# A change to a kernel

A Trainium2 kernel in Tile. Each change is traced through the code before it is run; then its result is given, and at the end why.

## The inputs

From the reference program:

~~~python
D_MODEL = 1024
BATCH = 1
SEQ = 512
DEPTH = 2
N_MIXERS = 4
D_FF = 2816
NORM_EPS = 1e-6
N_SUBLAYERS = 3
N_ADA = 3 * N_SUBLAYERS
POOL_WINDOWS = (2, 4, 8, 16)
POOL_GROUP = D_MODEL // len(POOL_WINDOWS)
POOL_MAX_W = max(POOL_WINDOWS)
FOX_HEADS = 16
FOX_HEAD_DIM = D_MODEL // FOX_HEADS
FOX_BLOCK = 128
S5_GROUP = 16
S5_GROUPS = D_MODEL // S5_GROUP
S5_STATE = 64
S5_DT_MIN = 1e-3
S5_DT_MAX = 1e-1
CONV_WIDTH = 3
LAYERS_PER_MIXER = tuple(len(range(m, DEPTH, N_MIXERS)) for m in range(N_MIXERS))
HEAD_DIM = 64
A_HEADS = 8
B_HEADS = 4
DILATED_CONFIGS = ((128, 1), (512, 4), (2048, 16))
MAX_WINDOW = 2048
Q_BLOCK = 128
A_WIDTH = A_HEADS * HEAD_DIM
B_QK_WIDTH = B_HEADS * 2 * HEAD_DIM
B_V_WIDTH = B_HEADS * 2 * HEAD_DIM
ATTN_IN = 3 * A_WIDTH + 2 * B_QK_WIDTH + B_V_WIDTH
ATTN_OUT = A_WIDTH + B_V_WIDTH
ATTN_SPLITS = (A_WIDTH, 2 * A_WIDTH, 3 * A_WIDTH, 3 * A_WIDTH + B_QK_WIDTH, 3 * A_WIDTH + 2 * B_QK_WIDTH)
LRU_WIDTH = D_MODEL
LRU_BLOCKS = 8
def setup_inputs(seed=0):
    out = dict(first_inputs(seed))
    for name, value in second_inputs(seed + 1).items():
        if name != "x":
            out[name + "_2"] = value
    return out
def setup_inputs(seed=0):
    import zlib
    import numpy as np
    out = dict(_drawn_inputs(seed))
    spreads = {}
    factors = {'norm_g': 3.893,
     'pool_scale': 3.228,
     'fox_q_gain': 8.0,
     'fox_k_gain': 8.0,
     'attn_norm_2': 3.626,
     'a_q_norm_2': 32.708,
     'a_k_norm_2': 40.372,
     'b_q_norm_2': 7.292,
     'b_k_norm_2': 7.352,
     'b_sub_norm_2': 157.857,
     'b_lam_q1_2': 32.448,
     'b_lam_k1_2': 200.0,
     'rec_norm_2': 20.439,
     'rec_conv_b_2': 13.783,
     'rec_gate_a_b_2': 58.646,
     'rec_gate_x_b_2': 57.278,
     'ffn_norm_2': 18.45,
     'ffn_conv_b_2': 31.924}
    for name, (base, spread) in spreads.items():
        noise = np.random.default_rng([zlib.crc32(name.encode()), seed]).standard_normal(out[name].shape)
        drawn = base * np.exp(spread * noise) if base else spread * noise
        out[name] = __import__('jax').numpy.asarray(drawn.astype(out[name].dtype))
    for name, factor in factors.items():
        out[name] = (out[name] * factor).astype(out[name].dtype)
    return out
~~~

## The kernel

This version passes the check below. Parts that the changes do not touch are left out, as marked.

~~~python
import math
import numpy as np
import concourse.bass as bass
from concourse import mybir
F32 = mybir.dt.float32
F32R = mybir.dt.float32r
BF16 = mybir.dt.bfloat16
I32 = mybir.dt.int32
AF = mybir.ActivationFunctionType
ALU = mybir.AluOpType
AX = mybir.AxisListType
P = 128
S = 512
NT = S // P
D = 1024
KD = D // P
# ... lines 17 to 20 left out
CH = 8
NCHUNK = 501 + 16
FULL = [(0, S)]
HALVES = [(0, 256), (256, 512)]
# ... lines 25 to 34 left out
NV = _o
def f32(ap):
    return ap.bitcast(F32)
class Net:
    def __init__(self, tc, ins, out, pools):
        self.tc, self.nc, self.i, self.out = tc, tc.nc, ins, out
        self.con, self.wp, self.act, self.sm, self.ps, self.dr = pools
        self.order = []
# ... lines 43 to 48 stand in the diff
        return f"{s}_{self.n}"
    def slot(self, dt=F32, w=512, s="a"):
        return self.act.tile([P, w], dt, tag="act", name=self.name(s))
    def ahead(self, tag):
        return self.act.tile([P, S], F32, tag=tag, name=self.name(tag), bufs=FBB)
    def small(self, w, s="s"):
        return self.sm.tile([P, w], F32, tag=f"sm{w}", name=self.name(s))
    def bank(self, tag, s="ps"):
        return self.ps.tile([P, 512], F32, tag=tag, name=self.name(s))
    def vec(self, name, k=0, n=1):
        o = VOFF[name] + k
        return self.vecs[:, o:o + n]
    def weight(self, *desc):
        nc = self.nc
# ... lines 63 to 69 stand in the diff
                nc.sync.dma_start(raw, self.i["wstream"][c])
                nc.scalar.activation(h, raw, AF.Copy)
                (nc.gpsimd if self.pool_subs else nc.vector).tensor_tensor(l, raw, f32(h), ALU.subtract)
            self.cur = (h, l)
            if self.ada_q:
                self.ada_tile(*self.ada_q.pop(0))
        self.order.append(desc)
        return self.cur[0][:, k * P:(k + 1) * P], self.cur[1][:, k * P:(k + 1) * P]
    def weight2(self, descs):
        for d in descs:
            self.weight(*d)
        k = (len(self.order) - 1) % CH - 1
        return self.cur[0][:, k * P:(k + 2) * P], self.cur[1][:, k * P:(k + 2) * P]
    def mm3(self, out, w, x, start, stop):
        mm = self.nc.tensor.matmul
        mm(out, w[0], x[0], start=start, stop=False)
        mm(out, w[0], x[1], start=False, stop=False)
        mm(out, w[1], x[0], start=False, stop=stop)
    def split(self, y, h, l, hbias=None):
        self.nc.scalar.activation(h, y, AF.Copy)
        self.nc.vector.tensor_tensor(l, y, f32(h), ALU.subtract)
    def ada_tile(self, l, s, comp, k):
        nc = self.nc
        col = (l * 9 + s * 3 + comp) * KD + k
        raw = self.wp.tile([P, D], F32, tag="raw", name=self.name("raw"), bufs=RAWB)
        nc.sync.dma_start(raw, self.i["ada_t"][l, ((s * 3 + comp) * KD + k) * P:((s * 3 + comp) * KD + k + 1) * P, :])
        init = self.vec("ada_b", col)
        for t in range(2):
            r = raw[:, t * 512:(t + 1) * 512]
            nc.vector.tensor_tensor_reduce(r, r, self.cond[t], 1.0, init, ALU.mult, ALU.add, self.mod[:, col:col + 1])
            init = self.mod[:, col:col + 1]
    def ada_need(self, l, s, comps):
        for comp in comps:
            for k in range(KD):
                self.ada_q.append((l, s, comp, k))
    def ada_flush(self):
        while self.ada_q:
            self.ada_tile(*self.ada_q.pop(0))
    def modcols(self, l, s, comp):
        o = (l * 9 + s * 3 + comp) * KD
        return self.mod[:, o:o + KD]
    def adaln_cols(self, l, s):
        a = self.small(KD, "ada_a")
        self.nc.vector.scalar_tensor_tensor(a, self.modcols(l, s, 1), 1.0, self.vec("norm_g", (l * 3 + s) * KD, KD),
                                            ALU.add, ALU.mult)
        return a, self.modcols(l, s, 0)
# ... lines 116 to 123 left out
    def rstd(self, ss, w, n):
        nc = self.nc
        v, y, t = self.small(w, "v"), self.small(w, "y"), self.small(w, "t")
        nc.vector.tensor_scalar(v, ss, 1.0 / n, EPS, ALU.mult, ALU.add)
        nc.vector.tensor_scalar(y.bitcast(I32), v.bitcast(I32), -0.5, 1597463007, ALU.mult, ALU.add)
        for _ in range(3):
            nc.vector.tensor_tensor(t, y, y, ALU.mult)
            nc.vector.scalar_tensor_tensor(t, t, -0.5, v, ALU.mult, ALU.mult)
            nc.vector.scalar_tensor_tensor(y, t, 1.5, y, ALU.add, ALU.mult)
        return y
    def square(self, m, t0, t1, late):
        nc = self.nc
        if m == 0:
            if t0 == 0:
                self.acc = self.slot(s="acc")
            nc.scalar.activation(self.acc[:, t0:t1], self.x[:, 0, t0:t1], AF.Square)
            return
        sq = self.slot(s="sq")
# ... lines 142 to 177 stand in the diff
        if coef is None:
            nc.vector.tensor_tensor(x, ps[:, t0:t1], x, ALU.add)
        else:
            nc.vector.scalar_tensor_tensor(x, ps[:, t0:t1], coef[:, m:m + 1], x, ALU.mult, ALU.add)
        if final == "norm":
# ... lines 183 to 230 stand in the diff
                h, lo = self.slot(F32R), self.slot(F32R)
                self.split(y, h, lo)
                hid.append((h, lo))
# ... lines 234 to 268 stand in the diff
        dm = df = 0.0
        k = 0
        for c, fn in main:
            fn()
            dm += c
            while k < len(fill) and df + 0.5 * fill[k][0] <= tf * dm / tm:
                df += fill[k][0]
                fill[k][1]()
                k += 1
# ... lines 278 to 292 stand in the diff
                mm(o, xh, wh, start=k == 0 and i % 2 == 0, stop=False)
                mm(o, xh, wl, start=False, stop=False)
# ... lines 295 to 301 stand in the diff
        mm = self.nc.tensor.matmul
        def half(b):
            st = {}
            def unit(k):
                if k == 0:
                    st["ps"] = self.bank("mm")
                ps = st["ps"]
                wh, wl = self.weight2(desc(k))
# ... lines 310 to 321 left out
    def qk_units(self, hn, desc, gq, gk, out):
# ... lines 323 to 336 left out
        def turn(b, g):
            t = self.bank("mm")
            for i in range(NT):
                c = (i % 2) * 256 + b * P
                nc.tensor.transpose(t[:, i * P:(i + 1) * P], raws[i // 2][:, c:c + P], self.ident)
            h, l = self.slot(F32R, s="qkh"), self.slot(F32R, s="qkl")
            nc.scalar.activation(h, t, AF.Identity, scale=g)
            nc.vector.scalar_tensor_tensor(l, t, g, f32(h), ALU.mult, ALU.subtract)
            out.append((h, l))
# ... lines 346 to 354 left out
    def score_units(self, qk, j, bias, masked, ps, nrs):
        nc = self.nc
        o = 64 * j
        def unit(i):
# ... lines 359 to 362 left out
            nmax, rs = nrs
# ... lines 364 to 377 left out
    def value_units(self, ps, v, o, first, last):
        nc = self.nc
        pts = {}
        def turn(j):
            if j == 0:
                first()
            t = self.bank("t", "pt")
            for i in range(j, NT):
                nc.tensor.transpose(t[:, (i - j) * P:(i - j + 1) * P], ps[i][:, j * P:(j + 1) * P], self.ident)
            pt = self.pack(pts, NT - 1 - j)
            n = (NT - j) * P
            (nc.vector.tensor_copy if j == PTD else nc.scalar.copy)(pt[:, :n], t[:, :n])
        def unit(i):
            for j in range(i + 1):
                nc.tensor.matmul(o(i), pts[NT - 1 - j][:, (i - j) * P:(i - j + 1) * P], v(j), start=j == 0, stop=j == i)
            if i == NT - 1:
                last()
        return ([(0.11 * (NT - j), lambda j=j: turn(j)) for j in range(NT)]
                + [(0.21 * (i + 1), lambda i=i: unit(i)) for i in range(NT)])
    def out_units(self, ot, outs):
        def unit():
            t = self.bank("t")
            for i in range(NT):
                self.nc.tensor.transpose(t[:, i * P:(i + 1) * P], ot[:, i * P:(i + 1) * P], self.ident)
            h, l = self.slot(F32R, s="oh"), self.slot(F32R, s="ol")
            self.nc.scalar.copy(h, t)
            self.nc.vector.tensor_tensor(l, t, f32(h), ALU.subtract)
            outs.append((h, l))
        return [(0.43, unit)]
    def plain_pair(self, qk, bias2, masked, v, ots):
        nc = self.nc
        st = {}
        heads = []
        for hh in range(2):
            ps, nrs = {}, []
# ... lines 413 to 417 left out
            def last(hh=hh):
# ... lines 419 to 424 left out
            heads.append((self.score_units(qk, hh, lambda i, hh=hh: bias2()[hh](i), masked, ps, nrs),
                          self.value_units(ps, lambda j, hh=hh: v(j, hh),
                                           lambda i, hh=hh: st["o"].rearrange("p (i h e)->p i h e", i=NT, h=2)[:, i, hh, :],
                                           first, last)))
        return heads
    def diff_head(self, qk, bias, v, nlam, lam_init, ots):
        nc = self.nc
        p0, p1, n0, n1 = {}, {}, [], []
        st = {}
# ... lines 434 to 442 left out
        def last():
            ot, sq = self.slot(s="ot"), self.slot(s="osq")
            o3, ot3 = (u.rearrange("p (i e)->p i e", i=NT) for u in (st["o"], ot))
            nc.vector.tensor_tensor(ot3, o3, st["rc"].unsqueeze(2).broadcast_to([P, NT, P]), ALU.mult)
            nc.gpsimd.tensor_tensor(sq, ot, ot, ALU.mult)
            ss = self.small(4, "oss")
            nc.vector.tensor_reduce(ss, sq.rearrange("p (i e)->p i e", i=NT), AX.X, ALU.add)
            r = self.rstd(ss, 4, 2 * 64)
            nc.vector.tensor_tensor(ot3, ot3, r.unsqueeze(2).broadcast_to([P, NT, P]), ALU.mult)
            nc.vector.scalar_tensor_tensor(ot3, ot3, 1.0 - lam_init, self.bsub.unsqueeze(1).broadcast_to([P, NT, P]),
                                           ALU.mult, ALU.mult)
# ... lines 454 to 480 stand in the diff
                more = units(2, range(n - 2)) + [turn(n - 2)] + [u for m in range(3) for u in units(m, [n - 2])]
            main = []
            for su, vu in heads[p]:
# ... lines 484 to 486 left out
                    order = [x for i in range(8) for x in ((su, i), (tv, i))]
                main += [l[i] for l, i in order if i < len(l)]
                tv = vu
# ... lines 490 to 508 stand in the diff
            z, e, mn = self.slot(), self.slot(), self.slot()
            nc.scalar.activation(z[:nh], pf[:nh], AF.Identity, bias=self.vec("fox_b_f")[:nh])
            nc.scalar.activation(e[:nh], z[:nh], AF.Abs)
            nc.scalar.activation(e[:nh], e[:nh], AF.Exp, scale=-1.0)
            nc.scalar.activation(e[:nh], e[:nh], AF.Ln, bias=1.0)
            nc.vector.tensor_scalar(mn[:nh], z[:nh], 0.0, None, ALU.min)
            nc.vector.tensor_tensor(e[:nh], e[:nh], mn[:nh], ALU.subtract)
            cum = self.slot(s="cum")
            nc.vector.tensor_tensor_scan(cum[:nh], self.ones[:nh].broadcast_to([nh, S]), e[:nh], 0.0, ALU.mult, ALU.add)
            st["cum"] = self.dr.tile([nh, S], F32, tag="cum", name=self.name("cumd"))
            nc.sync.dma_start(st["cum"], cum[:nh])
        def biases(p):
            if ("b", p) not in st:
                st["b", p] = []
                for head in (2 * p, 2 * p + 1):
                    b = self.ahead("fb")
# ... lines 525 to 545 stand in the diff
            if k == 0:
                pss[m] = self.bank("mm")
            self.mm3(pss[m], self.weight(*w, k, m), outs[k], k == 0, k == KD - 1)
        def rest(outs):
# ... lines 550 to 564 stand in the diff
            g = self.small(1, "gq")
            nc.vector.tensor_scalar(g, self.vec(f"{n}_q_norm_2"), 0.125, None, ALU.mult)
            gs[n] = (g, self.vec(f"{n}_k_norm_2"))
        lv = self.lamv
        ls = self.small(4, "lam")
        junk = self.slot()
        for t in range(2):
            nc.vector.tensor_tensor_reduce(junk[:, :64], lv[:, 128 * t:128 * t + 64], lv[:, 128 * t + 64:128 * t + 128],
                                           1.0, 0.0, ALU.mult, ALU.add, ls[:, t:t + 1])
        nc.scalar.activation(ls[:, :2], ls[:, :2], AF.Exp)
        nlam = self.small(1, "nlam")
        lam_init = 0.8 - 0.6 * math.exp(-0.3 * 0)
        nc.vector.tensor_tensor(nlam, ls[:, 1:2], ls[:, 0:1], ALU.subtract)
        nc.vector.tensor_scalar(nlam, nlam, -lam_init, None, ALU.add)
        st = {}
        def toep(h):
# ... lines 581 to 624 stand in the diff
                    self.conv_into(c, ps, "ffn_conv_w_2", l * 3 * 48, 48, 3, self.vec("ffn_conv_b_2", l * 48 + q), q)
                    cs.append(c)
                nc.scalar.activation(cs[0], cs[0], AF.Gelu_apprx_tanh)
                nc.vector.tensor_tensor(cs[0], cs[0], cs[1], ALU.mult)
                h, lo = self.slot(F32R), self.slot(F32R)
                self.split(cs[0], h, lo)
# ... lines 631 to 637 stand in the diff
        e, z, w, p, m = (self.small(KD, "sp") for _ in range(5))
        nc.scalar.activation(e, ap, AF.Abs)
        nc.scalar.activation(e, e, AF.Exp, scale=-1.0)
        nc.vector.tensor_scalar(z, e, 2.0, None, ALU.add)
# ... lines 642 to 644 left out
        nc.vector.tensor_scalar(p, w, 1.0 / 17, 1.0 / 15, ALU.mult, ALU.add)
        for q in (13, 11, 9, 7, 5, 3, 1):
            nc.vector.tensor_tensor(p, p, w, ALU.mult)
            nc.vector.tensor_scalar(p, p, 1.0 / q, None, ALU.add)
        nc.vector.scalar_tensor_tensor(p, z, 2.0, p, ALU.mult, ALU.mult)
        nc.vector.tensor_scalar(m, ap, -1.0, 0.0, ALU.mult, ALU.max)
# ... lines 651 to 688 stand in the diff
                nc.scalar.activation(a, ys[n], AF.Exp, scale=-1.0)
                last = nc.scalar.activation(ys[n], ys[n], AF.Tanh, scale=0.5)
                aa.append(a)
# ... lines 692 to 711 stand in the diff
        for k, t in enumerate(self.cond):
            nc.sync.dma_start(t, i["c"][:, k * 512:(k + 1) * 512].broadcast_to([P, 512]))
            nc.scalar.activation(t, t, AF.Silu)
        self.x = con.tile([P, KD, S], F32, name="xres")
# ... lines 716 to 719 left out
        self.ident = con.tile([P, P], F32, name="ident")
# ... lines 721 to 726 left out
        nc.vector.tensor_copy(self.ident16, self.ident)
        self.rcnt = con.tile([P, 16], F32, name="rcnt")
        nc.sync.dma_start(self.rcnt, i["rcnt"])
        self.lamv = con.tile([P, 256], F32, name="lamv")
        nc.sync.dma_start(self.lamv, i["lamv"].broadcast_to([P, 256]))
        self.bsub = con.tile([P, P], F32, name="bsub")
        nc.sync.dma_start(self.bsub, i["b_sub_norm"].broadcast_to([P, P]))
        self.mod = con.tile([P, 144], F32, name="mod")
        self.ones = con.tile([P, 1], F32, name="ones")
# ... lines 736 to 778 stand in the diff
            tc.tile_pool(name="act", bufs=ACTB) as act, \
            tc.tile_pool(name="sm", bufs=10) as sm, \
            tc.tile_pool(name="dr", bufs=1, space=bass.MemoryType.DRAM) as dr, \
            tc.tile_pool(name="pmm", bufs=MMB, space=bass.MemoryType.PSUM) as pmm, \
            tc.tile_pool(name="paux", bufs=2, space=bass.MemoryType.PSUM) as paux, \
            tc.tile_pool(name="pt", bufs=TB, space=bass.MemoryType.PSUM) as pt, \
            tc.tile_pool(name="po", bufs=1, space=bass.MemoryType.PSUM) as po:
        class Banks:
# ... lines 787 to 793 stand in the diff
    v = np.asarray(v).reshape(-1, P)
    return v.T
def shape_constants():
    dist = np.arange(P)[:, None] + 384 - np.arange(S)[None, :]
# ... lines 798 to 801 left out
    toep = []
# ... lines 803 to 807 left out
    rcnt = np.broadcast_to(1.0 / np.arange(1, 17), (P, 16))
    f = lambda a: np.ascontiguousarray(a, dtype=np.float32)
    return dict(toep=f(np.stack(toep)), tri=f(tri), rcnt=f(rcnt), ident=np.eye(P, dtype=np.float32))
SHAPES = dict(wstream=(NCHUNK, P, CH * P), ada_t=(2, 9 * D, D), xt=(KD, P, S), c=(1, D), vecs=(P, NV),
              lamv=(1, 256), b_sub_norm=(1, P), toep=(12, P, S), tri=(P, P), rcnt=(P, 16), ident=(P, P))
def pack(inputs, order):
    a = {k: np.asarray(v) for k, v in inputs.items()}
    f = np.ascontiguousarray
    ws = np.zeros((NCHUNK, P, CH * P), np.float32)
# ... lines 817 to 820 left out
    vec = np.zeros((P, NV), np.float32)
# ... lines 822 to 849 left out
~~~

## The check

Each version is built for the chip and then run in the instruction-level simulator with its race detector on. The run must end, and the outputs must be finite and agree with the reference within bounds. A version can fail by a data race, a semaphore race, a deadlock, NaN or inf, wrong values, a read of memory that it has not written, or a refusal by the build. The simulator fills memory that was never written with NaN and refuses most reads of bytes that still belong to an earlier tile. Tile gives a tile its slot at its first write; tiles of one tag take their slots in the order in which the code first writes them, while other ready work may be reordered; a deadlock over slots is found when the kernel is built.

## Change 1, to the kernel above

~~~diff
--- before.py
+++ after.py
@@ -43,6 +43,8 @@
         self.cur = None
         self.ada_q = []
         self.pool_subs = False
+        self.pre = PRE
+        self.rs = {}
         self.n = 0
     def name(self, s):
         self.n += 1
@@ -63,7 +65,7 @@
         n = len(self.order)
         c, k = divmod(n, CH)
         if k == 0:
-            with self.tc.high_priority(offset=PRE):
+            with self.tc.high_priority(offset=self.pre):
                 raw = self.wp.tile([P, CH * P], F32, tag="raw", name=self.name("raw"), bufs=RAWB)
                 h = self.wp.tile([P, CH * P], F32R, tag="wh", name=self.name("wh"), bufs=WB)
                 l = self.wp.tile([P, CH * P], F32R, tag="wl", name=self.name("wl"), bufs=WB)
@@ -142,36 +144,57 @@
         nc.scalar.activation(sq[:, :t1 - t0], self.x[:, m, t0:t1], AF.Square)
         eng = nc.vector if late else nc.gpsimd
         eng.tensor_tensor(self.acc[:, t0:t1], self.acc[:, t0:t1], sq[:, :t1 - t0], ALU.add)
-    def norm(self, gain, shift, split=True):
-        nc = self.nc
-        hs = [self.slot(F32R, s="hn") for _ in range(KD)] if split else None
-        ls = [self.slot(F32R, s="ln") for _ in range(KD)] if split else None
-        ys = [self.slot(s="yn") for _ in range(KD)]
-        for t0, t1 in HALVES:
-            nb = (t1 - t0) // P
+    @staticmethod
+    def run(units, inserts=()):
+        t = 0.0
+        inserts = list(inserts)
+        for c, fn in units:
+            while inserts and t >= inserts[0][0]:
+                inserts.pop(0)[1]()
+            fn()
+            t += c
+        for _, fn in inserts:
+            fn()
+    def stat(self, hf):
+        t0, t1 = HALVES[hf]
+        nb = (t1 - t0) // P
+        with self.tc.high_priority(offset=NPRI):
             st = self.bank("s", "st")
             for b in range(nb):
-                nc.tensor.matmul(st[:, b:b + 1], self.acc[:, t0 + b * P:t0 + (b + 1) * P], self.ones,
-                                 start=True, stop=True)
-            r = self.rstd(st[:, :nb], nb, D)
-            rb = self.bank("s", "rb")
-            for b in range(nb):
-                nc.tensor.matmul(rb[:, b * P:(b + 1) * P], r[:, b:b + 1].broadcast_to([P, P]), self.ident,
-                                 start=True, stop=True)
+                self.nc.tensor.matmul(st[:, b:b + 1], self.acc[:, t0 + b * P:t0 + (b + 1) * P], self.ones, start=True, stop=True)
+            self.rs[hf] = self.rstd(st[:, :nb], nb, D)
+    def spread(self, hf):
+        t0, t1 = HALVES[hf]
+        rb = self.bank("s", "rb")
+        for b in range((t1 - t0) // P):
+            self.nc.tensor.matmul(rb[:, b * P:(b + 1) * P], self.rs[hf][:, b:b + 1].broadcast_to([P, P]), self.ident,
+                                  start=True, stop=True)
+        return rb
+    def apply(self, k, hf, rb, gain, shift, hn):
+        nc = self.nc
+        t0, t1 = HALVES[hf]
+        w = t1 - t0
+        y = self.slot(s="yn")[:, :w]
+        nc.vector.scalar_tensor_tensor(y, self.x[:, k, t0:t1], gain[:, k:k + 1], rb[:, :w], ALU.mult, ALU.mult)
+        h, l = hn[k][0][:, t0:t1], hn[k][1][:, t0:t1]
+        if shift is None:
+            self.split(y, h, l)
+        else:
+            nc.scalar.activation(h, y, AF.Identity, bias=shift[:, k:k + 1])
+            nc.vector.scalar_tensor_tensor(l, y, shift[:, k:k + 1], f32(h), ALU.add, ALU.subtract)
+    def norm_half(self, hf, gain, shift, hn):
+        with self.tc.high_priority(offset=NPRI):
+            rb = self.spread(hf)
             for k in range(KD):
-                y = ys[k][:, t0:t1]
-                nc.vector.scalar_tensor_tensor(y, self.x[:, k, t0:t1], gain[:, k:k + 1], rb[:, :t1 - t0],
-                                               ALU.mult, ALU.mult)
-                if not split:
-                    nc.scalar.activation(y, y, AF.Identity, bias=shift[:, k:k + 1])
-                    continue
-                h, l = hs[k][:, t0:t1], ls[k][:, t0:t1]
-                if shift is None:
-                    self.split(y, h, l)
-                else:
-                    nc.scalar.activation(h, y, AF.Identity, bias=shift[:, k:k + 1])
-                    nc.vector.scalar_tensor_tensor(l, y, shift[:, k:k + 1], f32(h), ALU.add, ALU.subtract)
-        return list(zip(hs, ls)) if split else ys
+                self.apply(k, hf, rb, gain, shift, hn)
+    def boundary(self, tail, gain, shift, head):
+        hn = [(self.slot(F32R, s="hn"), self.slot(F32R, s="ln")) for _ in range(KD)]
+        h0, h1 = head(hn)
+        self.run(tail[0])
+        self.run(tail[1], [(SA, lambda: self.stat(0)), (SB, lambda: self.norm_half(0, gain, shift, hn))])
+        self.run(h0, [(SA, lambda: self.stat(1)), (SB, lambda: self.norm_half(1, gain, shift, hn))])
+        self.run(h1)
+        return hn
     def residual(self, m, t0, t1, ps, coef, final, late=False):
         nc = self.nc
         x = self.x[:, m, t0:t1]
@@ -183,48 +206,65 @@
             self.square(m, t0, t1, late)
         elif final == "out":
             nc.sync.dma_start(self.out[m][:, t0:t1], x)
-    def project_out(self, xs, desc, coef, final, m0=0):
+    def project_out(self, xs, desc, coef, final, m0=0, tail=0):
         n = len(xs)
-        tail = TAIL if final == "norm" else 0
         for m in range(m0, KD - tail):
             ps = self.bank("mm")
             for k in range(n):
                 self.mm3(ps, self.weight(*desc(k, m)), xs[k], k == 0, k == n - 1)
             self.residual(m, 0, S, ps, coef, final)
-        if tail:
-            ws = {m: [self.weight(*desc(k, m)) for k in range(n)] for m in range(KD - tail, KD)}
-            pss = {m: self.bank("mm") for m in ws}
-            for t0, t1 in HALVES:
-                for m in ws:
-                    for k in range(n):
-                        self.mm3(pss[m][:, t0:t1], ws[m][k], (xs[k][0][:, t0:t1], xs[k][1][:, t0:t1]), k == 0, k == n - 1)
-                    self.residual(m, t0, t1, pss[m], coef, final, late=True)
-    def project(self, xs, descs, parts):
+        ws, pss = {}, {}
+        def unit(m, hf, k):
+            t0, t1 = HALVES[hf]
+            if hf == 0:
+                ws[m, k] = self.weight(*desc(k, m))
+            if (m, hf) not in pss:
+                pss[m, hf] = pss[m, 1 - hf] = self.bank("mm")
+            ps = pss[m, hf]
+            self.mm3(ps[:, t0:t1], ws[m, k], (xs[k][0][:, t0:t1], xs[k][1][:, t0:t1]), k == 0, k == n - 1)
+            if k == n - 1:
+                with self.tc.high_priority(offset=NPRI):
+                    self.residual(m, t0, t1, ps, coef, final, late=True)
+        return [[(0.33, lambda m=m, hf=hf, k=k: unit(m, hf, k)) for m in range(KD - tail, KD) for k in range(n)] for hf in range(2)]
+    def project(self, xs, descs):
         pss = [self.bank("mm") for _ in descs]
         n = len(xs)
-        if parts is FULL:
-            for ps, desc in zip(pss, descs):
-                for k in range(n):
-                    self.mm3(ps, self.weight(*desc(k)), xs[k], k == 0, k == n - 1)
-            return pss
-        ws = [[self.weight(*desc(k)) for k in range(n)] for desc in descs]
-        for t0, t1 in parts:
-            for ps, w in zip(pss, ws):
-                for k in range(n):
-                    self.mm3(ps[:, t0:t1], w[k], (xs[k][0][:, t0:t1], xs[k][1][:, t0:t1]), k == 0, k == n - 1)
+        for ps, desc in zip(pss, descs):
+            for k in range(n):
+                self.mm3(ps, self.weight(*desc(k)), xs[k], k == 0, k == n - 1)
         return pss
-    def ffn1(self, l, s):
+    def head_units(self, hn, descs, pss, halves=True):
+        tags = ["mm", "mm", "mm", "o", "t", "t"]
+        ws = {}
+        def unit(j, k, hf):
+            if k == 0 and hf != 1:
+                pss.append(self.bank(tags[j]))
+            if hf != 1:
+                ws[j, k] = self.weight(*descs[j](k))
+            t0, t1 = (0, S) if hf is None else HALVES[hf]
+            self.mm3(pss[j][:, t0:t1], ws[j, k], (hn[k][0][:, t0:t1], hn[k][1][:, t0:t1]), k == 0, k == KD - 1)
+        nj = range(len(descs))
+        if not halves:
+            return [(0.65, lambda j=j, k=k: unit(j, k, None)) for k in range(KD) for j in nj], []
+        return ([(0.33, lambda j=j, k=k: unit(j, k, 0)) for k in range(KD) for j in nj],
+                [(0.33, lambda j=j, k=k: unit(j, k, 1)) for j in nj for k in range(KD)])
+    def ffn1(self, l, s, tail, ntail=2):
         nc = self.nc
         f = s // 2
-        a, shift = self.adaln_cols(l, s)
-        hn = self.norm(a, shift)
         nj = DFF // P
+        desc = lambda j: lambda k: ("ffn_w_in", (l, f), k, j)
         groups = [range(0, 11), range(11, nj)]
+        pss = []
+        if tail is None:
+            hn = self.begin(lambda hn: self.head_units(hn, [desc(q) for j in range(3) for q in (j, nj + j)], pss, False)[0])
+        else:
+            a, shift = self.adaln_cols(l, s)
+            hn = self.boundary(tail, a, shift,
+                               lambda hn: self.head_units(hn, [desc(q) for j in range(2) for q in (j, nj + j)], pss))
         for gi, g in enumerate(groups):
             hid = []
             for j in g:
-                descs = [lambda k, j=j: ("ffn_w_in", (l, f), k, j), lambda k, j=j: ("ffn_w_in", (l, f), k, nj + j)]
-                pg, pu = self.project(hn, descs, HALVES if j < HEAD else FULL)
+                pg, pu = pss[2 * j:2 * j + 2] if 2 * j < len(pss) else self.project(hn, [desc(j), desc(nj + j)])
                 y = self.slot()
                 nc.scalar.activation(y, pg, AF.Silu)
                 nc.vector.tensor_tensor(y, pu, y, ALU.mult)
@@ -234,35 +274,79 @@
             last = gi == len(groups) - 1
             if gi == 0:
                 coef = self.gate_cols(l, s, True)
-            self.project_out(hid, lambda k, m, j0=g[0]: ("ffn_w_out", (l, f), j0 + k, m), coef, "norm" if last else None)
-    def pool(self):
+            tail = self.project_out(hid, lambda k, m, j0=g[0]: ("ffn_w_out", (l, f), j0 + k, m), coef,
+                                    "norm" if last else None, tail=ntail if last else 0)
+        return tail
+    def begin(self, head):
+        nc = self.nc
+        for m in range(KD):
+            self.square(m, 0, S, True)
+        hn = [(self.slot(F32R, s="hn"), self.slot(F32R, s="ln")) for _ in range(KD)]
+        units = head(hn)
+        per = len(units) // KD
+        a, shift = self.small(KD, "ada_a"), self.modcols(0, 0, 0)
+        rbs = []
+        for hf in range(2):
+            self.stat(hf)
+        for hf in range(2):
+            rbs.append(self.spread(hf))
+        self.pre, self.pool_subs = 0, True
+        for k in range(KD):
+            for comp in (1, 0):
+                self.ada_tile(0, 0, comp, k)
+            nc.vector.scalar_tensor_tensor(a[:, k:k + 1], self.modcols(0, 0, 1)[:, k:k + 1], 1.0, self.vec("norm_g", k), ALU.add, ALU.mult)
+            for hf in range(2):
+                self.apply(k, hf, rbs[hf], a, shift, hn)
+            self.run(units[k * per:(k + 1) * per])
+        self.pre, self.pool_subs = PRE, False
+        return hn
+    def pool(self, tail):
         nc = self.nc
         a, shift = self.adaln_cols(0, 1)
-        ys = self.norm(a, shift, split=False)
         coef = self.gate_cols(0, 1, False)
         nc.vector.tensor_tensor(coef, coef, self.vec("pool_scale", 0, KD), ALU.mult)
-        xs = []
-        for k in range(KD):
-            w = 2 << (k // 2)
-            cur, d = ys[k], 1
-            while d < w:
-                nxt = self.slot(s="win")
-                eng = nc.vector if (k + d) % 2 else nc.gpsimd
-                eng.tensor_copy(nxt[:, :d], cur[:, :d])
-                eng.tensor_tensor(nxt[:, d:], cur[:, d:], cur[:, :S - d], ALU.add)
-                cur, d = nxt, 2 * d
-            nc.vector.tensor_tensor(cur[:, :w - 1], cur[:, :w - 1], self.rcnt[:, :w - 1], ALU.mult)
-            nc.vector.tensor_tensor(cur[:, :w - 1], cur[:, :w - 1], ys[k][:, :w - 1], ALU.subtract)
-            nc.vector.scalar_tensor_tensor(cur[:, w - 1:], cur[:, w - 1:], 1.0 / w, ys[k][:, w - 1:], ALU.mult, ALU.subtract)
-            h, l = self.slot(F32R), self.slot(F32R)
-            self.split(cur, h, l)
-            xs.append((h, l))
-        for m in range(KD):
+        ys = [self.slot(s="py") for _ in range(KD)]
+        cs = [self.slot(s="pc") for _ in range(KD)]
+        xs = [(self.slot(F32R, s="ph"), self.slot(F32R, s="pl")) for _ in range(KD)]
+        def windows(hf):
+            t0, t1 = HALVES[hf]
+            w = t1 - t0
+            rb = self.spread(hf)
+            for k in range(KD):
+                y, c = ys[k], cs[k]
+                nc.vector.scalar_tensor_tensor(y[:, t0:t1], self.x[:, k, t0:t1], a[:, k:k + 1], rb[:, :w], ALU.mult, ALU.mult)
+                nc.scalar.activation(y[:, t0:t1], y[:, t0:t1], AF.Identity, bias=shift[:, k:k + 1])
+                nc.vector.tensor_tensor_scan(c[:, t0:t1], self.ones.broadcast_to([P, w]), y[:, t0:t1],
+                                             c[:, t0 - 1:t0] if hf else 0.0, ALU.mult, ALU.add)
+                n = 2 << (k // 2)
+                d = self.slot(s="pd")
+                b = 0
+                if hf == 0:
+                    b = n
+                    nc.vector.tensor_tensor(d[:, :n], c[:, :n], self.rcnt[:, :n], ALU.mult)
+                    nc.vector.tensor_tensor(d[:, :n], d[:, :n], y[:, :n], ALU.subtract)
+                nc.gpsimd.tensor_tensor(d[:, b:w], c[:, t0 + b:t1], c[:, t0 + b - n:t1 - n], ALU.subtract)
+                nc.vector.scalar_tensor_tensor(d[:, b:w], d[:, b:w], 1.0 / n, y[:, t0 + b:t1], ALU.mult, ALU.subtract)
+                h, l = (t[:, t0:t1] for t in xs[k])
+                self.split(d[:, :w], h, l)
+        pss, ws = {}, {}
+        def unit(m, hf):
             g, e = divmod(m, 2)
+            t0, t1 = HALVES[hf]
+            if hf == 0:
+                pss[m] = {}
+                for k in range(2):
+                    ws[m, k] = self.weight("pool_w", (0, g), k, e)
             ps = self.bank("mm")
             for k in range(2):
-                self.mm3(ps, self.weight("pool_w", (0, g), k, e), xs[2 * g + k], k == 0, k == 1)
-            self.residual(m, 0, S, ps, coef, "norm")
+                x = xs[2 * g + k]
+                self.mm3(ps[:, t0:t1], ws[m, k], (x[0][:, t0:t1], x[1][:, t0:t1]), k == 0, k == 1)
+            with self.tc.high_priority(offset=NPRI):
+                self.residual(m, t0, t1, ps, coef, "norm", late=True)
+        self.run(tail[0])
+        self.run(tail[1], [(SA, lambda: self.stat(0)), (SB, lambda: windows(0))])
+        u = [[(0.66, lambda m=m, hf=hf: unit(m, hf)) for m in range(KD)] for hf in range(2)]
+        return ([(0.2, lambda: self.stat(1))] + u[0][:4] + [(0.4, lambda: windows(1))] + u[0][4:], u[1])
     @staticmethod
     def weave(main, fill):
         tm, tf = sum(c for c, _ in main) or 1.0, sum(c for c, _ in fill)
@@ -278,15 +362,14 @@
         for _, fn in fill[k:]:
             fn()
     def proj_units(self, hn, desc, done):
-        pss = []
+        pss, ws = [], {}
         mm = self.nc.tensor.matmul
-        cur = {}
         def unit(k, b):
             if k == 0:
                 pss.append(self.bank("mm"))
-            if b == 0:
-                cur["w"] = self.weight2(desc(k))
-            wh, wl = cur["w"]
+            if k not in ws:
+                ws[k] = self.weight2(desc(k))
+            wh, wl = ws[k]
             for i in (2 * b, 2 * b + 1):
                 o = pss[b][:, (i % 2) * 256:(i % 2) * 256 + 256]
                 xh, xl = hn[k][0][:, i * P:(i + 1) * P], hn[k][1][:, i * P:(i + 1) * P]
@@ -295,7 +378,7 @@
                 mm(o, xl, wh, start=False, stop=k == KD - 1 and i % 2 == 1)
             if k == KD - 1 and b == 1:
                 done(pss)
-        return [(0.65, lambda k=k, b=b: unit(k, b)) for k in range(KD) for b in range(2)]
+        return [[(0.65, lambda k=k, b=b: unit(k, b)) for k in range(KD)] for b in range(2)]
     def v_units(self, hn, desc, out):
         vs = []
         out.append(lambda j, c, w: vs[j // 2][:, (j % 2) * 256 + c:(j % 2) * 256 + c + w])
@@ -454,27 +537,34 @@
             ots.append(ot)
         s0, s1 = self.score_units(qk, 0, lambda i: bias()(i), False, p0, n0), self.score_units(qk, 1, lambda i: bias()(i), False, p1, n1)
         return [(s0 + s1, self.value_units(p0, v, lambda i: st["o"][:, i * P:(i + 1) * P], first, last))]
-    def attend(self, pairs, extra, wo):
+    def attend(self, tail, gain, shift, make, wo):
+        st = {}
+        def head(hn):
+            st["pairs"], st["extra"] = make(hn)
+            st["vq"] = [h for p in st["pairs"] if p["v"] for h in p["v"]]
+            qp, st["qt"] = st["pairs"][0]["qk"]
+            return qp[0] + st["vq"].pop(0), qp[1] + st["vq"].pop(0) + st["extra"] + st["qt"]
+        self.boundary(tail, gain, shift, head)
+        self.pool_subs = PSUB
+        pairs, vq = st["pairs"], st["vq"]
         n = len(pairs)
         ots = []
         heads = [p["heads"](ots) for p in pairs]
         tv = []
-        qp, qt = pairs[0]["qk"]
-        vq = [h for p in pairs if p["v"] for h in p["v"]]
-        self.weave(qp + extra + vq.pop(0) + vq.pop(0) + qt, [])
         outs = []
         turn = lambda i: (0.43, lambda: self.out_units(ots[i], outs)[0][1]())
         for p in range(n):
             fill = []
             if p + 1 < n:
                 qp, qt = pairs[p + 1]["qk"]
-                fill += qp
+                fill += [u for kk in zip(*qp) for u in kk]
                 if vq:
                     v = vq.pop(0)
                     fill += v[:LATE] + qt + v[LATE:]
                 else:
                     units, rest = wo(outs)
-                    fill += [turn(i) for i in range(p - 1)] + units(0, range(0, p - 1)) + qt
+                    fill = [turn(0)] + [u for i in range(1, p - 1) for u in fill[4 * i - 4:4 * i] + [turn(i)]]
+                    fill += units(0, range(0, p - 1)) + qt
             else:
                 k = len(outs)
                 fill = [turn(i) for i in range(k, n - 2)] + units(0, range(k, n - 2)) + units(1, range(n - 2))
@@ -490,19 +580,19 @@
             self.weave(main, fill)
         self.weave(tv, more)
         turn(n - 1)[1]()
-        rest(outs)
+        tail = rest(outs)
         self.pool_subs = False
-    def fox(self):
+        return tail
+    def fox(self, tail):
         nc = self.nc
         a, shift = self.adaln_cols(1, 1)
-        hn = self.norm(a, shift)
         gq = self.small(1, "gq")
         nc.vector.tensor_scalar(gq, self.vec("fox_q_gain"), 0.125, None, ALU.mult)
         gk = self.vec("fox_k_gain")
         W = "fox_w_in"
         nh = 16
         st = {}
-        def gate():
+        def gate(hn):
             pf = self.bank("mm")
             for k in range(KD):
                 self.mm3(pf, self.weight(W, (0,), k, 24), hn[k], k == 0, k == KD - 1)
@@ -525,21 +615,20 @@
                     nc.sync.dma_start(b, st["cum"][head:head + 1, :].broadcast_to([P, S]))
                     st["b", p].append(lambda i, b=b: b[:, :P * (i + 1)])
             return st["b", p]
-        pairs = []
-        vout = []
-        for p in range(8):
-            qk = []
-            d = dict(v=None)
-            if p % 2 == 0:
-                d["v"] = self.v_units(hn, lambda k, p=p: [(W, (0,), k, 16 + p), (W, (0,), k, 17 + p)], vout)
-            d["qk"] = self.qk_units(hn, lambda k, p=p: [(W, (0,), k, p), (W, (0,), k, 8 + p)], gq, gk, qk)
-            d["heads"] = lambda ots, p=p, qk=qk: self.plain_pair(
-                qk, lambda: biases(p), True, lambda j, hh: vout[p // 2](j, (p % 2) * P + hh * 64, 64), ots)
-            pairs.append(d)
+        def make(hn):
+            pairs, vout = [], []
+            for p in range(8):
+                qk = []
+                d = dict(v=None)
+                if p % 2 == 0:
+                    d["v"] = self.v_units(hn, lambda k, p=p: [(W, (0,), k, 16 + p), (W, (0,), k, 17 + p)], vout)
+                d["qk"] = self.qk_units(hn, lambda k, p=p: [(W, (0,), k, p), (W, (0,), k, 8 + p)], gq, gk, qk)
+                d["heads"] = lambda ots, p=p, qk=qk: self.plain_pair(
+                    qk, lambda: biases(p), True, lambda j, hh: vout[p // 2](j, (p % 2) * P + hh * 64, 64), ots)
+                pairs.append(d)
+            return pairs, [(5.2, lambda: gate(hn))]
         coef = self.gate_cols(1, 1, False)
-        self.pool_subs = PSUB
-        with self.tc.manual_schedule(engines={self.nc.tensor.engine}):
-            self.attend(pairs, [(5.2, gate)], lambda outs: self.wo_units(outs, ("fox_w_o", (0,)), coef))
+        return self.attend(tail, a, shift, make, lambda outs: self.wo_units(outs, ("fox_w_o", (0,)), coef))
     def wo_units(self, outs, w, coef):
         pss = {}
         def unit(m, k):
@@ -550,15 +639,14 @@
             for m in range(3):
                 unit(m, KD - 1)
                 self.residual(m, 0, S, pss[m], coef, "norm")
-            self.project_out(outs, lambda k, m: (*w, k, m), coef, "norm", m0=3)
+            return self.project_out(outs, lambda k, m: (*w, k, m), coef, "norm", m0=3, tail=3)
         return lambda m, ks: [(0.65, lambda m=m, k=k: unit(m, k)) for k in ks], rest
     def toeplitz(self, h):
         b = self.ahead("fb")
         self.nc.sync.dma_start(b, self.i["toep"][h])
         return lambda i: b[:, S - P * (i + 1):]
-    def hybrid(self):
-        nc = self.nc
-        hn = self.norm(self.vec("attn_norm_2", 0, KD), None)
+    def hybrid(self, tail):
+        nc = self.nc
         W = "attn_w_in_2"
         gs = {}
         for n in "ab":
@@ -581,44 +669,48 @@
             if h not in st:
                 st[h] = self.toeplitz(h)
             return st[h]
-        pairs = []
-        vout = []
-        for p in range(8):
-            qk = []
-            d = dict(v=None)
-            b = p >= 4
-            e = p % 4
-            if p % 2 == 0:
-                v0 = (20 if b else 8) + e
-                d["v"] = self.v_units(hn, lambda k, v0=v0: [(W, (0,), k, v0), (W, (0,), k, v0 + 1)], vout)
-            q0, k0 = (12 + e, 16 + e) if b else (e, 4 + e)
-            d["qk"] = self.qk_units(hn, lambda k, q0=q0, k0=k0: [(W, (0,), k, q0), (W, (0,), k, k0)], *gs["b" if b else "a"], qk)
-            if b:
-                d["heads"] = lambda ots, p=p, qk=qk, e=e: self.diff_head(
-                    qk, lambda: toep(8 + e), lambda j: vout[p // 2](j, (p % 2) * P, P), nlam, lam_init, ots)
-            else:
-                d["heads"] = lambda ots, p=p, qk=qk: self.plain_pair(
-                    qk, lambda: [toep(2 * p), toep(2 * p + 1)], False, lambda j, hh: vout[p // 2](j, (p % 2) * P + hh * 64, 64), ots)
-            pairs.append(d)
-        self.pool_subs = PSUB
-        with self.tc.manual_schedule(engines={self.nc.tensor.engine}):
-            self.attend(pairs, [], lambda outs: self.wo_units(outs, ("attn_w_out_2", (0,)), None))
+        def make(hn):
+            pairs = []
+            vout = []
+            for p in range(8):
+                qk = []
+                d = dict(v=None)
+                b = p >= 4
+                e = p % 4
+                if p % 2 == 0:
+                    v0 = (20 if b else 8) + e
+                    d["v"] = self.v_units(hn, lambda k, v0=v0: [(W, (0,), k, v0), (W, (0,), k, v0 + 1)], vout)
+                q0, k0 = (12 + e, 16 + e) if b else (e, 4 + e)
+                d["qk"] = self.qk_units(hn, lambda k, q0=q0, k0=k0: [(W, (0,), k, q0), (W, (0,), k, k0)], *gs["b" if b else "a"], qk)
+                if b:
+                    d["heads"] = lambda ots, p=p, qk=qk, e=e: self.diff_head(
+                        qk, lambda: toep(8 + e), lambda j: vout[p // 2](j, (p % 2) * P, P), nlam, lam_init, ots)
+                else:
+                    d["heads"] = lambda ots, p=p, qk=qk: self.plain_pair(
+                        qk, lambda: [toep(2 * p), toep(2 * p + 1)], False, lambda j, hh: vout[p // 2](j, (p % 2) * P + hh * 64, 64), ots)
+                pairs.append(d)
+            self.pool_subs = PSUB
+            return pairs, []
+        return self.attend(tail, self.vec("attn_norm_2", 0, KD), None, make,
+                           lambda outs: self.wo_units(outs, ("attn_w_out_2", (0,)), None))
     def conv_into(self, c, ps, wname, w0, stride, width, bias, k):
         nc = self.nc
         tap = lambda t: self.vec(wname, w0 + t * stride + k)
         nc.scalar.activation(c, ps, AF.Identity, bias=bias, scale=tap(width - 1))
         for s in range(1, width):
             nc.vector.scalar_tensor_tensor(c[:, s:], ps[:, :S - s], tap(width - 1 - s), c[:, s:], ALU.mult, ALU.add)
-    def conv_ffn(self, l):
-        nc = self.nc
-        hn = self.norm(self.vec("ffn_norm_2", l * KD, KD), None)
+    def conv_ffn(self, l, tail):
+        nc = self.nc
         nj = FDIM // P
+        desc = lambda j: lambda k: ("ffn_w_up_2", (l,), k, j)
         groups = [range(0, 12), range(12, nj)]
+        ahead = []
+        hn = self.boundary(tail, self.vec("ffn_norm_2", l * KD, KD), None,
+                           lambda hn: self.head_units(hn, [desc(q) for j in range(2) for q in (j, nj + j)], ahead))
         for gi, g in enumerate(groups):
             hid = []
             for j in g:
-                descs = [lambda k, j=j: ("ffn_w_up_2", (l,), k, j), lambda k, j=j: ("ffn_w_up_2", (l,), k, nj + j)]
-                pss = self.project(hn, descs, HALVES if j < HEAD else FULL)
+                pss = ahead[2 * j:2 * j + 2] if j < 2 else self.project(hn, [desc(j), desc(nj + j)])
                 cs = []
                 for ps, q in zip(pss, (j, nj + j)):
                     c = self.slot(s="conv")
@@ -631,7 +723,9 @@
                 hid.append((h, lo))
             last = gi == len(groups) - 1
             final = None if not last else ("norm" if l == 0 else "out")
-            self.project_out(hid, lambda k, m, j0=g[0]: ("ffn_w_down_2", (l,), j0 + k, m), None, final)
+            tail = self.project_out(hid, lambda k, m, j0=g[0]: ("ffn_w_down_2", (l,), j0 + k, m), None, final,
+                                    tail=2 if final == "norm" else 0)
+        return tail
     def softplus_neg8(self):
         nc = self.nc
         ap = self.vec("rec_a_param_2", 0, KD)
@@ -651,38 +745,49 @@
         nc.vector.tensor_tensor(p, p, m, ALU.add)
         nc.vector.tensor_scalar(p, p, 8.0, None, ALU.mult)
         return p
-    def recurrent(self):
+    def recurrent(self, tail):
         nc = self.nc
         tc = self.tc
         sp8 = self.softplus_neg8()
-        hn = self.norm(self.vec("rec_norm_2", 0, KD), None)
         W = "rec_w_in_2"
-        ys, ivs = [], []
-        sig = None
-        for n in range(KD):
-            (ps,) = self.project(hn, [lambda k: (W, (0,), k, KD + n)], HALVES if n < HEAD else FULL)
-            xr = self.slot(s="xr")
-            self.conv_into(xr, ps, "rec_conv_w_2", 0, KD, 4, self.vec("rec_conv_b_2", n), n)
+        desc = lambda m: lambda k: (W, (0,), k, m)
+        ahead = []
+        hn = self.boundary(tail, self.vec("rec_norm_2", 0, KD), None,
+                           lambda hn: self.head_units(hn, [desc(KD + n) for n in range(4)], ahead))
+        self.pool_subs = True
+        xr, ys, ivs, sig = {}, {}, {}, []
+        def conv(n, ps):
+            x = self.slot(s="xr")
+            self.conv_into(x, ps, "rec_conv_w_2", 0, KD, 4, self.vec("rec_conv_b_2", n), n)
             h, l = self.slot(F32R), self.slot(F32R)
-            self.split(xr, h, l)
-            pa, px = self.bank("mm"), self.bank("mm")
+            self.split(x, h, l)
+            xr[n] = x, h, l
+        def gates(n):
+            x, h, l = xr.pop(n)
+            pa, px = self.bank("t"), self.bank("t")
             y, iv = self.slot(s="ry"), self.slot(s="iv")
-            self.gate_w = self.weight("rec_gate_a_w_2", (0, n), 0, 0)
-            self.mm3(pa, self.gate_w, (h, l), True, True)
+            self.mm3(pa, self.weight("rec_gate_a_w_2", (0, n), 0, 0), (h, l), True, True)
             self.mm3(px, self.weight("rec_gate_x_w_2", (0, n), 0, 0), (h, l), True, True)
             nc.scalar.activation(y, pa, AF.Sigmoid, bias=self.vec("rec_gate_a_b_2", n))
-            sig = nc.scalar.activation(iv, px, AF.Sigmoid, bias=self.vec("rec_gate_x_b_2", n))
+            sig.append(nc.scalar.activation(iv, px, AF.Sigmoid, bias=self.vec("rec_gate_x_b_2", n)))
             nc.vector.tensor_scalar(y, y, sp8[:, n:n + 1], None, ALU.mult)
-            nc.vector.tensor_tensor(iv, iv, xr, ALU.mult)
-            ys.append(y)
-            ivs.append(iv)
-        gates = []
+            nc.vector.tensor_tensor(iv, iv, x, ALU.mult)
+            ys[n], ivs[n] = y, iv
+        for n in range(4):
+            conv(n, ahead[n])
+        for n in range(4, KD):
+            conv(n, self.project(hn, [desc(KD + n)])[0])
+            for g in ((0, 1), (2, 3), (4,), (5,))[n - 4]:
+                gates(g)
+        pgs = []
         for n in range(KD):
-            (ps,) = self.project(hn, [lambda k: (W, (0,), k, n)], FULL)
+            (ps,) = self.project(hn, [desc(n)])
+            if n < 2:
+                gates(6 + n)
             g = self.slot(s="gate")
-            nc.vector.tensor_copy(g, ps)
-            gates.append(g)
-        aa, last = [], sig
+            nc.scalar.copy(g, ps)
+            pgs.append(g)
+        aa, last = [], sig[-1]
         with tc.issue_after(last.ins):
             for n in range(KD):
                 a = self.slot(s="la")
@@ -692,20 +797,22 @@
         with tc.issue_after(last.ins):
             for n in range(KD):
                 last = nc.scalar.activation(ys[n], ys[n], AF.Sqrt)
-        outs = []
         with tc.issue_after(last.ins):
             for n in range(KD):
-                nc.scalar.activation(gates[n], gates[n], AF.Gelu_apprx_tanh)
+                nc.scalar.activation(pgs[n], pgs[n], AF.Gelu_apprx_tanh)
+        outs = []
         for n in range(KD):
             u, a = ys[n], aa[n]
             nc.vector.scalar_tensor_tensor(u, a, 1.0, u, ALU.add, ALU.mult)
             nc.vector.tensor_tensor(u, u, ivs[n], ALU.mult)
             nc.vector.tensor_tensor_scan(ivs[n], a, u, 0.0, ALU.mult, ALU.add)
-            nc.vector.tensor_tensor(u, ivs[n], gates[n], ALU.mult)
+            nc.vector.tensor_tensor(u, ivs[n], pgs[n], ALU.mult)
             h, l = self.slot(F32R), self.slot(F32R)
             self.split(u, h, l)
             outs.append((h, l))
-        self.project_out(outs, lambda k, m: ("rec_w_out_2", (0,), k, m), None, "norm")
+        tail = self.project_out(outs, lambda k, m: ("rec_w_out_2", (0,), k, m), None, "norm", tail=3)
+        self.pool_subs = False
+        return tail
     def load(self):
         nc, i, con = self.nc, self.i, self.con
         self.cond = [self.slot(s="cond") for _ in range(2)]
@@ -736,43 +843,40 @@
         nc.vector.memset(self.ones, 1.0)
     def go(self):
         self.load()
-        for m in range(KD):
-            self.square(m, 0, S, False)
-        self.ada_need(0, 0, (0, 1))
-        self.ada_flush()
         self.ada_need(0, 0, (2,))
         self.ada_need(0, 1, (0, 1, 2))
         self.ada_need(0, 2, (0, 1))
-        self.ffn1(0, 0)
+        t = self.ffn1(0, 0, None, ntail=4)
         self.ada_flush()
-        self.pool()
+        t = self.pool(t)
         self.ada_need(0, 2, (2,))
         self.ada_need(1, 0, (0, 1))
-        self.ffn1(0, 2)
+        t = self.ffn1(0, 2, t)
         self.ada_flush()
         self.ada_need(1, 0, (2,))
         self.ada_need(1, 1, (0, 1, 2))
         self.ada_need(1, 2, (0, 1, 2))
-        self.ffn1(1, 0)
+        t = self.ffn1(1, 0, t)
         self.ada_flush()
-        self.fox()
-        self.ffn1(1, 2)
-        self.hybrid()
-        self.conv_ffn(0)
-        self.recurrent()
-        self.conv_ffn(1)
+        t = self.fox(t)
+        t = self.ffn1(1, 2, t)
+        t = self.hybrid(t)
+        t = self.conv_ffn(0, t)
+        t = self.recurrent(t)
+        self.conv_ffn(1, t)
 PRE = 300
+NPRI = 500
 MMB = 3
 TB = 2
-LATE = 5
+LATE = 6
 PTD = 2
 PSUB = True
 RAWB = 4
-WB = 5
-ACTB = 56
+WB = 7
+ACTB = 50
 FBB = 4
-TAIL = 1
-HEAD = 1
+SA = 2.0
+SB = 5.4
 def build(tc, ins, out):
     with tc.tile_pool(name="con", bufs=1) as con, \
             tc.tile_pool(name="wp", bufs=4) as wp, \
@@ -787,7 +891,8 @@
             def tile(self, shape, dt, tag, name):
                 return {"mm": pmm, "s": paux, "t": pt, "o": po}[tag].tile(shape, dt, tag=tag, name=name)
         net = Net(tc, ins, out, (con, wp, act, sm, Banks(), dr))
-        net.go()
+        with tc.manual_schedule(engines={tc.nc.tensor.engine}):
+            net.go()
         assert len(net.order) == NCHUNK * CH, len(net.order)
     return net.order
 def cols(v):
~~~

### Trace

1. Diff inventory, in order.
- `Net.__init__`: adds `self.pre` and `self.rs`. `weight`: the priority offset becomes `self.pre`.
- `norm` becomes `run`, `stat`, `spread`, `apply`, `norm_half`, `boundary`. These touch PSUM tag "s" and act slots "hn", "ln", "yn".
- `project_out`: returns two lists of deferred units for the last `tail` columns. Touches PSUM tag "mm" and tags "wh"/"wl".
- `project` loses its halves; `head_units` is new, with tags mm, mm, mm, o, t, t.
- `ffn1`, `begin`, `pool`: new start, scans in place of doubling windows, deferred tails.
- `proj_units`, `attend`, `fox`, `wo_units`, `hybrid`: split by halves, built inside `boundary`.
- `conv_ffn`, `recurrent`: heads taken early; gates use tag "t".
- `go`: threads the tails, with `ntail=4` in the first `ffn1`.
- Constants: `WB` 5 to 7, `ACTB` 56 to 50, `LATE` 5 to 6. `build` puts all of `net.go()` under `manual_schedule` on the tensor engine.

2. Weight count and pairing. `assert len(net.order) == NCHUNK * CH` needs an unchanged count. `begin` takes 3*2*8 = 48 weights for j = 0..2, and `2 * j < len(pss)` skips exactly those in the loop. A tail takes its weights only when hf is 0. `proj_units` stores `ws[k]`, one `weight2` per k as before. `weight2` needs an even position: the FFN groups add multiples of 8 and the fox gate adds 8. In `attend` at p = 6, the slices `fill[0:4]` to `fill[12:16]` carry all 16 zipped units, so no pair is lost, and the single output weights follow them. Closed.

3. Start. Are `a`, `shift` and `rs` written before use in `begin`? `stat(0)`, `stat(1)`, `spread(0)`, `spread(1)` ask for four "s" tiles on two buffers. Each `st` tile is released when the first `rstd` instruction has read it, which needs no later PE work. `ada_tile(0, 0, comp, k)` writes column k of both components before `a[:, k:k + 1]` and `apply`. The six heads hold mm*3, o, t*2, which is exactly 3 + 1 + 2 buffers, with the two `rb` tiles in "s". Each head finishes in the k = 7 units, and silu or the multiply then reads it. The j = 3 `project` asks for "mm" after those reads have been issued. Closed.

4. Weight tiles held by a tail. With `ntail=4` and 11 hidden tiles in the second group, tail[0] takes 4*11 = 44 weights. That group begins on a multiple of 8 and first spends 4*11 = 44 on m = 0..3, so the tail starts at offset 4 in a chunk. It spans 4 + 8*5 = 44, which is six chunks, under `WB = 7`. The question of a weight-slot stall closes on `WB = 7`.

5. PSUM banks held by the same tail. The allocating lines are `if (m, hf) not in pss:` and `pss[m, hf] = pss[m, 1 - hf] = self.bank("mm")`. One tile serves both halves of a column, so its life runs from the hf = 0, k = 0 matmul to the hf = 1 residual. The return line makes two lists, hf = 0 for every m, then hf = 1 for every m. `t = self.ffn1(0, 0, None, ntail=4)` gives m = 4, 5, 6, 7.
`pool` runs `self.run(tail[0])` first:
- unit (4, 0, 0): first write of tile A, mm buffer 1;
- unit (5, 0, 0): tile B, buffer 2;
- unit (6, 0, 0): tile C, buffer 3;
- unit (7, 0, 0): tile D, a fourth buffer.
The pool is `pmm` with `bufs=MMB`, and `MMB = 3` is unchanged. Tag "mm" cannot borrow: `Banks` maps "s", "t" and "o" to other pools, and 3 + 2 + 2 + 1 = 8 banks are already the whole PSUM the Trainium skill gives per partition.

6. Can a buffer come free before D? Earlier "mm" tiles (m = 0..3 of the same `project_out`) are released by their residuals, so A, B and C do get slots. After that, only A, B and C occupy the pool. A's release depends on all its accessors, including the matmuls of `unit(4, 1, k)` in tail[1] and the residual on columns 256 to 512. Those matmuls are emitted after `unit(7, 0, 10)`.

7. Could the scheduler lift `unit(4, 1, 0)` above `unit(7, 0, 0)`? Its data would allow it: weights and hidden tiles are already present. But `with tc.manual_schedule(engines={tc.nc.tensor.engine}):` now encloses `net.go()`, which holds PE instructions in written order. The `high_priority` block covers the residual only, not the matmuls. So D's first matmul waits for A's release, and A's release waits for a PE instruction behind that matmul. This is a cycle on every schedule that keeps PE order.

8. Other tails against three buffers. The FFN and `conv_ffn` tails use 2; `wo_units` and `recurrent` use 3, preceded by residuals that release their banks. A head tile that needs a bank of such a tail waits on an hf = 1 residual, which is already behind issued PE work. Those fit; only `ntail=4` exceeds the pool. `pool`'s own `unit` asks for a fresh bank per half, so eight columns do not accumulate there.

9. Act slots in `pool`. ys, cs and xs come to 8 + 8 + 16 = 32, and 22 hidden halves still live make 54 against `ACTB = 50`. Is that another cycle? The hidden tiles are freed by tail[1] matmuls, which, once their banks exist, wait on no windows result; the stall would resolve. Not a fault by itself.

10. Pool arithmetic. For hf = 0, `c[:, t0 + b - n:t1 - n]` is `c[:, 0:256-n]`. For hf = 1 it is `c[:, 256-n:512-n]`, all written by the scans. The scan seed `c[:, 255:256]` is written in the first half. GpSimd reads and writes only SBUF here, which respects the Trainium skill's PSUM page. Closed.

11. Recurrent. The four heads use mm*3 and o; `gates` uses the two "t" buffers and reads both tiles with Sigmoid, so no count is exceeded. `desc(KD + n)` binds its column. Closed.

12. Space. Two more buffers each of wh and wl add 16 KiB per partition, and six fewer act slots return 12 KiB. Growth is 4 KiB; some tile declarations are left out, so no total can be formed.

13. Weighing. The fourth live "mm" tile in the first FFN's tail is certain from the printed counts: four columns, three buffers, each column needing its buffer until the second list, and PE pinned to written order. A slot deadlock is found when the kernel is built, before any value is computed. The remaining doubt is how strictly the manual schedule fixes the order. The forecast is a deadlock.

Verdict before the run: it deadlocks (chance of passing: 5 in 100).

### Result

The version deadlocked.

~~~text
DeadlockException: Deadlock detected!
Tile wh_546_3201 (needed by I-3204, InstActivation from kernel.py::73) is waiting for a slot of tag 'wh' of pool 'wp' (bufs=7); all of that tag's slots are held by wh_426_2557, wh_465_2629, wh_470_2664, wh_473_2694, wh_478_2729, wh_483_2764, wh_525_3081.
Tile raw_604_3487 (needed by I-3488, InstDMACopy from kernel.py::97) is waiting for a slot of tag 'raw' of pool 'wp' (bufs=4); all of that tag's slots are held by raw_545_3200, raw_586_3393, raw_597_3447, raw_601_3481.
Tile ps_481_2753 (needed by I-2754, InstMatmult from kernel.py::87) is waiting for a slot of tag 'mm' of pool 'pmm' (bufs=3); all of that tag's slots are held by ps_463_2615, ps_468_2659, ps_476_2709.
If the tiles on a line above must be live at the same time, raise bufs= for their tag or give some of them another tag.
  line 949, in kernel: with tile.TileContext(nc) as tc:
~~~

## Trying a fix

Step 5 found this. On the 'mm' line, ps_463, ps_468 and ps_476 are columns m = 4, 5 and 6, and the waiting ps_481 is m = 7. `ntail=4` exceeds `MMB = 3`; the 'wh' and 'raw' lines likely follow. Three columns fit; no ninth bank exists.

~~~diff
--- before.py
+++ after.py
@@ -847,5 +847,5 @@
         self.ada_need(0, 1, (0, 1, 2))
         self.ada_need(0, 2, (0, 1))
-        t = self.ffn1(0, 0, None, ntail=4)
+        t = self.ffn1(0, 0, None, ntail=3)
         self.ada_flush()
         t = self.pool(t)
~~~

Columns 5 to 7 take the three mm buffers, so the second list follows without a fourth. Their 33 weights start at offset 7 and span five chunks; two pool chunks bring that to `WB = 7`. The act slots of `windows(0)` exceed 50 for a while, but the queued tail matmuls free hidden tiles. The main doubt is what the first deadlock hid: act counts in attention. Chance of passing: 66 in 100.

The patched version passed the check.

The pass confirms that three columns fit the three "mm" buffers, and that no further deadlock, race or wrong value appears in the check; the patched version was not run on a chip. The patch cures the fault for the check. It gives up one deferred column: m = 4 of the first `ffn1` is now finished whole before `pool`. Placing a fourth column's bank under the idle tag "t" in `project_out` is another, untested place.

## Why change 1 failed

The rule comes from the code and the message: where PE order is fixed, the tiles of one tag that live from the first pass to the second may not outnumber its `bufs`. Before the change, `TAIL = 1` let one column live across the halves. The printed `manual_schedule` blocks enclosed only the two `attend` calls, so PE order was not fixed in this projection.

On a chip. The build stops while the instructions are being ordered, so no program exists and nothing reaches a chip.

The trace in hindsight. The forecast of a deadlock before the first run was right. Steps 5 to 7 decided it, and they hold.

The recount agrees: 4*11 = 44 tail weights starting at offset 4 make six chunks, and the banks are 3 + 2 + 2 + 1 = 8.

The result settles the doubt in step 13 on how strictly the manual schedule binds the order. The act pressure of step 9, 32 + 22 = 54 against 50, also stands in the patched version, so it did not deadlock there. Step 12 formed no total because declarations are left out; the patched version, with the same pools, passed the build.

To carry over. When a projection is split into two passes over the same columns and PE order is fixed, count the columns whose PSUM tile lives from the first pass to the second, for every call's tail width, against that tag's `bufs`.
